# A change to a kernel

A Trainium2 kernel in raw Bass. Each change is traced through the code before it is run; then its result is given, and at the end why.

## The inputs

From the reference program:

~~~python
D_MODEL = 1024
BATCH = 1
SEQ = 512
DEPTH = 2
HEAD_DIM = 64
N_Q_HEADS = 12
N_KV_HEADS_A = 4
N_MEM_HEADS = 4
N_MEM = 256
MIX_WIDTH = (N_Q_HEADS + N_MEM_HEADS) * HEAD_DIM
W_IN_A = (N_Q_HEADS + 2 * N_KV_HEADS_A + N_MEM_HEADS) * HEAD_DIM
W_IN_B = (3 * N_Q_HEADS + N_MEM_HEADS) * HEAD_DIM
WINDOW = 128
BLOCK = 128
GRID_W = 64
NA_ROWS_MAX = 8
NA_COLS = 16
D_FF = -(-8 * D_MODEL // (3 * 256)) * 256
N_LAYERS_A = (DEPTH + 1) // 2
N_LAYERS_B = DEPTH // 2
EPS = 1e-6
NEG_INF = -1e30
N_META = 16
D_CONV = 512
CONV_A_WIDTH = 3
DN_HEADS = 4
DN_HEAD_DIM = 128
DN_DIM = DN_HEADS * DN_HEAD_DIM
DN_CONV_WIDTH = 4
DN_CHUNK = 64
D_MIX = D_CONV + DN_DIM
IN_DIM = 3 * D_CONV + 4 * DN_DIM + 2 * DN_HEADS
SWA_HEADS = 16
SWA_KV_HEADS = 4
SWA_HEAD_DIM = 64
SWA_WINDOW = 128
SWA_BLOCK = 128
D_FF_2 = 2816
FFN_CONV_WIDTH = 3
N_EVEN = (DEPTH + 1) // 2
N_ODD = DEPTH // 2
_drawn_inputs = setup_inputs
def setup_inputs(seed=0):
    out = dict(first_inputs(seed))
    for name, value in second_inputs(seed + 1).items():
        if name != "x":
            out[name + "_2"] = value
    return out
def setup_inputs(seed=0):
    import zlib
    import numpy as np
    out = dict(_drawn_inputs(seed))
    spreads = {}
    factors = {'norm_mix': 3.776,
     'norm_mem': 8.0,
     'sink_a': 78.351,
     'dn_norm_w_2': 3.446,
     'swa_q_norm_w_2': 8.0,
     'swa_k_norm_w_2': 8.0,
     'swa_sinks_2': 8.0}
    for name, (base, spread) in spreads.items():
        noise = np.random.default_rng([zlib.crc32(name.encode()), seed]).standard_normal(out[name].shape)
        drawn = base * np.exp(spread * noise) if base else spread * noise
        out[name] = __import__('jax').numpy.asarray(drawn.astype(out[name].dtype))
    for name, factor in factors.items():
        out[name] = (out[name] * factor).astype(out[name].dtype)
    return out
~~~

## The kernel

This version passes the check below. Parts that the changes do not touch are left out, as marked.

~~~python
import math
from contextlib import ExitStack, contextmanager
import concourse.bass as bass
from concourse import mybir
P = 128
D = 1024
DT = D // P
META = 16
SEQ = 512
TOK = META + SEQ
HALF = TOK // 2
MEM = 256
HD = 64
# ... lines 14 to 16 left out
UP, DOWN = DT, FF_J
EPS = 1e-6
NEG = -1e30
RING = 2
BANK = 512
KEY_STEP = P + META
# ... lines 23 to 25 left out
RPB_R, RPB_C, GRID = 15, 31, 64
# ... lines 27 to 31 left out
class Stage:
    def __init__(self, kind, slab0, pair0, tile0, tn0, ffn0, col0, h, blk=None, pre=None, post=None, to=None,
                 nf=None, nv=None, nt=None, blocks=None, bias=None, sink=None, qt=None, kt=None, group=None, y=None,
                 layer=None, conv=None, y2=None, what=None, n=None):
        self.kind, self.blk, self.layer = kind, blk, layer
        self.slab0, self.pair0 = slab0, pair0
        self.tile0, self.tn0, self.ffn0, self.col0 = tile0, tn0, ffn0, col0
        self.h, self.to, self.pre, self.post = h, to, pre, post
        self.nf, self.nv = nf, nv
        self.nt, self.blocks, self.bias, self.sink = nt, blocks, bias, sink
        self.qt, self.kt, self.group, self.y = qt, kt, group, y
        self.conv, self.y2, self.what, self.n = conv, y2, what, n
class Norm:
    def __init__(self, n, sq0, gain, blk, dual=False):
        self.n, self.sq0, self.gain, self.blk, self.dual = n, sq0, gain, blk, dual
def plan():
    out = []
    c = dict(slab=0, pair=0, tile=0, tn=0, ffn=0, col=0)
    kinds, norms = [], []
    side = [0]
    def slabs(n, size):
        kinds.extend([size] * n)
        c["slab"] += n
    def add(kind, **kw):
        kw.setdefault("h", side[0])
        out.append(Stage(kind, **{k + "0": v for k, v in c.items()}, **kw))
        return out[-1]
    def norm(gain, blk, dual=False):
# ... lines 60 to 62 left out
    def proj(nf, nv, blk):
        add("proj", nf=nf, nv=nv, blk=blk, pre=norms[-1])
        slabs(nf + nv, UP)
        c["col"] += 1
    def att(**kw):
        s = add("att", **kw)
        c["pair"] += kw["nt"] * len(kw["blocks"])
        c["tile"] += kw["nt"]
    def tail(gain, blk, layer, conv, following):
        up = norm(gain, blk)
        add("out", blk=blk, y2=conv and layer == 0, post=up, to=1 - side[0])
        slabs(DT, UP)
        side[0] = 1 - side[0]
        add("ffn", blk=blk, layer=layer, conv=conv, pre=up, post=following and norm(*following), to=side[0])
        for _ in range(FF_G):
# ... lines 78 to 81 left out
    add("memkv", pre=of_mem, post=norm(1, 1))
    slabs(8, UP)
    c["col"] += 1
    a_blocks = [dict(q=META + P * b, nq=P, keys=[(META + P * max(b - 1, 0), P * (min(b + 1, 3) - max(b - 1, 0) + 1))],
                     chunks=[(P * i, P, max(b - 1, 0) + i) for i in range(min(b + 1, 3) - max(b - 1, 0) + 1)],
                     bias=P if b == 0 else 0) for b in range(4)]
    n_blocks = [dict(q=META + P * b, nq=P, keys=[(META, SEQ)], chunks=[(P * i, P, i) for i in range(4)],
                     bias=(RPB_R // 2 - 1 - 2 * b) * GRID) for b in range(4)]
    m_blocks = [dict(q=META + P * b, nq=P, keys=[(0, MEM)], chunks=[(P * i, P, i) for i in range(2)], bias=0)
                for b in range(4)]
    s_blocks = [dict(q=0, nq=META, keys=[(P, META)], chunks=[(0, META, 4)], bias="meta"),
                dict(q=META, nq=P, keys=[(0, KEY_STEP)], chunks=[(0, P, 0), (P, META, 4)], bias="first")]
    for b in range(1, 4):
        s_blocks.append(dict(q=META + P * b, nq=P, keys=[(KEY_STEP * (b - 1), P + KEY_STEP)],
                             chunks=[(0, P, b - 1), (KEY_STEP, P, b), (P, META, 4)], bias="band"))
    proj(10, 2, 1)
    att(nt=6, blocks=a_blocks, bias="alibi", sink=0, qt=0, kt=6, group=3, y=0, layer=0)
    att(nt=2, blocks=m_blocks, bias=None, sink=None, qt=8, kt=0, group=1, y=6, layer=0)
    tail(2, 1, 0, False, (3, 1))
    proj(14, 6, 1)
    att(nt=6, blocks=n_blocks, bias="rpb", sink=None, qt=0, kt=6, group=1, y=0, layer=1)
    att(nt=2, blocks=m_blocks, bias=None, sink=None, qt=12, kt=0, group=1, y=6, layer=1)
    tail(4, 1, 1, False, (6, 2, True))
    add("even", pre=norms[-1])
    slabs(28, UP)
    c["col"] += 1
    add("tn", what="l2", n=8)
    c["tn"] += 8
    add("delta")
    add("tn", what="head", n=4)
# ... lines 112 to 118 stand in the diff
    return out, kinds
def delta_steps(n):
    levels = [s for s in range(1, LEVELS) if (1 << s) < n]
    pe = ["rows", "kk", "kq", "at"]
    dve = ["kc", "vc", "gb", "row", "dcol", "dlast", "dt", "dtm", "dl", "dlm", "a1", "a", "qk", "at",
           "x1", "x", "xt1", "xt"]
    pool = [("am", s) for s in levels]
    act = ["erow", "edec", "elast", "edt", "edl"]
    for s in levels:
# ... lines 128 to 134 left out
def build(nc, d):
# ... lines 136 to 140 left out
    with ctx:
        def sb(name, shape, dt=f32):
            return ctx.enter_context(nc.sbuf_tensor(name, shape, dt))
        def sem(name):
            return ctx.enter_context(nc.semaphore(name))
        x = sb("x", [P, DT, TOK])
        raw = sb("raw", [P, RING, DOWN * P])
        w_hi = sb("w_hi", [P, RING, DOWN * P], f32r)
        w_lo = sb("w_lo", [P, RING, DOWN * P], f32r)
        cst = sb("cst", [P, d["consts"].shape[1]])
        ident, ones, halves, tri = (cst[:, i * P:(i + 1) * P] for i in range(4))
# ... lines 152 to 163 left out
        dn_gain, q_gain, k_gain, eps_col = (vec[:, o + 60 + i:o + 61 + i] for i in range(4))
# ... lines 165 to 190 left out
        h_hi, h_lo, act_hi, act_lo, qk, val = [], [], [], [], [], []
# ... lines 192 to 215 left out
        sq = small("sq", [P, 2, TOK], f32, 4096)
# ... lines 217 to 220 left out
        root = small("root", [P, 2, TOK], f32, 4096 + 2 * TOK)
# ... lines 222 to 233 left out
        after_eq, before = (dn_cst[:, i * P:(i + 1) * P] for i in range(2))
# ... lines 235 to 243 left out
        ps = ctx.enter_context(nc.psum_tensor("ps", [P, 8 * BANK], f32))
        def bank(k):
            return ps[:, k * BANK:(k + 1) * BANK]
        def chunks(blk):
            return {0: [(0, 0, MEM)], 1: [(0, META, SEQ)], 2: [(0, 0, HALF), (BANK, HALF, HALF)]}[blk]
        def acc(s, blk):
            v = ps[:, s * 2 * BANK:(s + 1) * 2 * BANK]
            if blk == 2:
                return v.rearrange("p (c n) -> p c n", c=2)[:, :, 0:HALF]
            return v[:, 0:chunks(blk)[0][2]]
        def halves_of(t, blk):
            return t.rearrange("p (c n) -> p c n", c=2) if blk == 2 else t
        def span(blk):
            return slice(chunks(blk)[0][1], chunks(blk)[-1][1] + chunks(blk)[-1][2])
        def quad(k, n):
            return ps[:, k * BANK:k * BANK + DN_H * n].rearrange("p (h n) -> p h n", h=DN_H)
        def tn_segments(st):
            return {"l2": (qkv, [(0, 4, float(P) ** -0.5), (4, 4, 1.0)], 1.0),
                    "qk": (qk[st.h], [(0, 8, q_gain), (8, 2, k_gain)], 1.0 / HD),
                    "head": (qkv, [(8, 4, dn_gain)], 1.0 / P)}[st.what]
        mem_loaded, cst_loaded, loaded = sem("mem_loaded"), sem("cst_loaded"), sem("loaded")
        raw_full = [sem(f"raw_full{s}") for s in range(RING)]
        hi_done, lo_done, pe_done = sem("hi_done"), sem("lo_done"), sem("pe_done")
        acc_free = [sem(f"acc_free{s}") for s in range(RING)]
# ... lines 268 to 282 left out
        tn_sq, tn_ms, tn_rt, tn_r, tn_out = (sem(n) for n in ("tn_sq", "tn_ms", "tn_rt", "tn_r", "tn_out"))
# ... lines 284 to 289 left out
        COLS = {0: [(0, P), (P, P)], 1: [(META + P * b, P) for b in range(4)],
# ... lines 291 to 334 left out
        def _(sp):
# ... lines 336 to 399 left out
            for s in range(RING):
                sp.wait_ge(acc_free[s], n_slabs // 2)
# ... lines 402 to 404 left out
        def _(pool):
# ... lines 406 to 410 left out
            def stream(upto):
                nonlocal at
                upto = min(upto, n_slabs)
                while at < upto:
# ... lines 415 to 418 left out
                    with pool.Fori(0, (end - at) // 2) as i:
                        for s in range(RING):
                            split_lo(i + q0, s, size)
                    at = end
            def prepare(st):
                nb = len(st.blocks)
                t = slice(0, TOK) if st.bias == "band" else slice(META, TOK)
                def split(hi, lo, src, done):
                    nc.gpsimd.tensor_copy(hi, src).then_inc(hi_staged, 1)
                    pool.wait_ge(hi_staged, done)
                    return nc.gpsimd.tensor_tensor(lo, src, hi.bitcast(f32), ALU.subtract)
# ... lines 430 to 432 left out
                def stage_q(i):
                    read_before(i, s_done)
                    split(q_hi[:, i % 2, t], q_lo[:, i % 2, t], qk[st.h][:, st.qt + i, t], 2 * (i + st.tile0) + 1)
                def stage_k(i):
                    if st.bias == "band":
                        at = i // st.group + st.kt
                        keys = qk[st.h][:, at, META:TOK].rearrange("p (b n) -> p b n", n=P)
                        meta = qk[st.h][:, at, 0:META].unsqueeze(1).to_broadcast([P, 4, META])
                        hi, lo = (k[:, i % 2, :].rearrange("p (b n) -> p b n", n=KEY_STEP) for k in (k_hi, k_lo))
                        nc.gpsimd.tensor_copy(hi[:, :, P:KEY_STEP], meta)
                        nc.gpsimd.tensor_copy(hi[:, :, 0:P], keys).then_inc(hi_staged, 1)
                        pool.wait_ge(hi_staged, 2 * (i + st.tile0) + 2)
                        nc.gpsimd.tensor_tensor(lo[:, :, P:KEY_STEP], meta, hi[:, :, P:KEY_STEP].bitcast(f32),
                                                ALU.subtract)
                        nc.gpsimd.tensor_tensor(lo[:, :, 0:P], keys, hi[:, :, 0:P].bitcast(f32),
                                                ALU.subtract).then_inc(qk_staged, 1)
                        return
                    if st.bias is None:
                        src, kt = mk[:, st.layer, i, :], slice(0, MEM)
                    else:
                        src, kt = qk[st.h][:, i // st.group + st.kt, t], t
                    split(k_hi[:, i % 2, kt], k_lo[:, i % 2, kt], src, 2 * (i + st.tile0) + 2).then_inc(qk_staged, 1)
                def stage_v(i):
                    read_before(i, pv_done)
                    if st.bias is None:
# ... lines 458 to 460 left out
                    n = 2 if st.bias is None else 4
                    last = nc.gpsimd.tensor_copy(v_st[:, i % 2, 0:n, :], src)
                    if st.bias == "band":
# ... lines 464 to 466 left out
                def mask(i):
                    if st.bias != "rpb":
# ... lines 469 to 471 left out
                    for h in range(2):
                        nc.gpsimd.tensor_tensor(
                            bias_sb[:, i % 2, h, :].rearrange("p (r c) -> p r c", c=GRID), rpb_raw[:, h, :, ::-1],
                            grid_mask.unsqueeze(1).to_broadcast([P, RPB_R - 1, GRID]), ALU.add)\
                            .then_inc(rpb_masked, 1)
                return [stage_q, stage_k, stage_v, mask]
            def attend(st, nxt, nv):
                nb = len(st.blocks)
                def y_lo(i, b):
                    c = st.blocks[b]
                    q = slice(c["q"], c["q"] + c["nq"])
                    k = i * nb + (b + st.pair0)
                    pool.wait_ge(y_hi_ready, k + 1)
                    nc.gpsimd.tensor_tensor(h_lo[st.h][:, st.y + i, q], y_sb[:, (i * nb + b) % 2, 0:c["nq"]],
                                            h_hi[st.h][:, st.y + i, q].bitcast(f32), ALU.subtract)\
# ... lines 487 to 496 stand in the diff
                    for s in range(RING):
                        pool.wait_ge(acc_free[s], st.slab0 // 2)
                    chores[2](0)
                    stream(st.slab0 + 2)
                def tile(i, chores, tile0):
                    for b in range(nb):
                        if b < 4 and chores:
                            chores[b](tile0)
# ... lines 505 to 515 left out
            def gated_split(st):
                pool.wait_ge(ba_done, 1)
                for s in range(RING):
                    pool.wait_ge(acc_free[s], st.slab0 // 2)
                for m in range(4):
                    nc.gpsimd.tensor_copy(h_hi[st.h][:, m, :], conv_y[:, m, :]).then_inc(gated_hi, 1)
                    pool.wait_ge(gated_hi, m + 1)
                    nc.gpsimd.tensor_tensor(h_lo[st.h][:, m, :], conv_y[:, m, :], h_hi[st.h][:, m, :].bitcast(f32),
                                            ALU.subtract).then_inc(gated_lo, 1)
            def head_split(st):
                for j in range(4):
                    pool.wait_ge(head_hi, j + 1)
                    nc.gpsimd.tensor_tensor(h_lo[st.h][:, 4 + j, :], normed_o[:, j % 2, :],
                                            h_hi[st.h][:, 4 + j, :].bitcast(f32), ALU.subtract).then_inc(head_lo, 1)
# ... lines 530 to 543 left out
            for n, st in enumerate(stages):
                if st.kind == "tn" and st.what == "l2":
                    stream(st.slab0)
                    gated_split(st)
                    stream(st.slab0 + 2)
                if st.kind == "delta":
                    delta()
                if st.kind == "tn" and st.what == "head":
                    head_split(st)
                if st.kind == "proj":
                    stream(st.slab0 + st.nf + st.nv)
                if st.kind == "att":
                    nxt = stages[n + 1] if stages[n + 1].kind == "att" else None
                    before = next(t for t in reversed(stages[:n]) if t.kind in ("proj", "att"))
                    attend(st, nxt, before.nv)
            stream(n_slabs)
        @block.scalar
        def _(act):
            def split_hi(q, s, size=UP):
                if isinstance(q, int) and 2 * q + s >= n_slabs:
                    return
                act.wait_ge(raw_full[s], 16 * q + 16)
                if not (isinstance(q, int) and q == 0):
                    act.wait_ge(pe_done, 2 * q + s - 1)
                nc.scalar.activation(w_hi[:, s, 0:size * P], raw[:, s, 0:size * P], ACT.Copy).then_inc(hi_done, 1)
# ... lines 569 to 589 left out
            def split_ahead(q0, n, size=UP):
                with act.Fori(0, n) as i:
                    for s in range(RING):
                        split_hi(i + (q0 + 1), s, size)
            def split_and_round(q0, nm, to, size, last):
                for k in range(DT):
                    i, s = k // 2, k % 2
                    split_hi(q0 + 1 + i, s, size if i < DT // 2 - 1 else last)
                    act.wait_ge(acc_free[s], q0 + 1 + i)
                    round_tile(nm, x, h_hi[to], k)
                    square(nm, x, k)
            def root_mean(nm):
                act.wait_ge(ssq_done, nm.n + 1)
                if nm.dual:
# ... lines 604 to 606 left out
                    nc.scalar.activation(rstd_f[:, SEQ_T], rstd_f[:, SEQ_T], ACT.Exp, scale=-0.5).then_inc(f_root, 1)
# ... lines 608 to 611 left out
                    nc.scalar.activation(rstd[:, :], rstd[:, :], ACT.Exp, scale=-0.5).then_inc(f_rstd, 1)
                    return
                t = span(nm.blk)
                nc.scalar.activation(halves_of(rstd[:, t], nm.blk), acc(2, nm.blk), ACT.Ln, scale=1.0 / D,
                                     bias=eps_col).then_inc(ln_ready, 1)
                act.wait_ge(ln_ready, nm.n + 1)
                nc.scalar.activation(rstd[:, t], rstd[:, t], ACT.Exp, scale=-0.5).then_inc(rstd_ready, 1)
            def first_pair(st, table=None):
                q0 = st.slab0 // 2
                split_hi(q0 + 1, 0)
                root_mean(st.pre)
                if table:
                    act.preload_act_table_set(table)
                split_hi(q0 + 1, 1)
# ... lines 626 to 700 left out
            def ffn(st):
                g0 = st.ffn0 * FF_T
                t = span(st.blk)
                for g in range(FF_G):
                    q0 = (st.slab0 + g * (2 * FF_J + DT)) // 2
                    def body(j, ahead):
                        done = j + g0 + g * FF_J
                        split_hi(j + q0 + 1, 0, ahead)
                        if isinstance(j, int) and j == 0 and g == 0:
                            root_mean(st.pre)
# ... lines 711 to 713 left out
                        else:
                            act.wait_ge(acc_free[0], j + q0 + 1)
                        nc.scalar.activation(acc(2, st.blk), acc(2, st.blk), ACT.Silu).then_inc(silu_ready, 1)
                        split_hi(j + q0 + 1, 1, ahead)
                        act.wait_ge(acc_free[1], j + q0 + 1)
                        nc.scalar.activation(halves_of(act_hi[st.h][:, j, t], st.blk), acc(3, st.blk), ACT.Copy)\
# ... lines 720 to 726 left out
                    if g == FF_G - 1 and st.post:
                        split_and_round(q0 + FF_J, st.post, st.to, DOWN, UP)
                    else:
                        split_ahead(q0 + FF_J, DT // 2 - 1, DOWN)
                        for s in range(RING):
                            split_hi(q0 + FF_J + DT // 2, s)
            def even(st):
                q0 = st.slab0 // 2
                first_pair(st, SILU_SET)
                split_ahead(q0 + 1, 5)
                with act.Fori(0, 6) as i:
                    for s in range(RING):
                        split_hi(i + (q0 + 7), s)
                    for s in range(RING):
                        act.wait_ge(ev_conv, 2 * i + s + 1)
                        nc.scalar.activation(qkv[:, 2 * i + s, :], conv[:, s, :], ACT.Silu).then_inc(ev_silu, 1)
                with act.Fori(0, 2) as i:
                    for s in range(RING):
                        split_hi(i + (q0 + 13), s)
                    for s in range(RING):
                        act.wait_ge(acc_free[s], i + (q0 + 13))
                        nc.scalar.activation(zed[:, 2 * i + s, :], zed[:, 2 * i + s, :], ACT.Silu)
                act.preload_act_table_set(ROOT_SET)
                act.wait_ge(ba_dve, 4)
                nc.scalar.activation(dn_s[:, 1, :, :], ba[:, :, 0:DN_H], ACT.Exp, scale=-1.0).then_inc(ba_act, 1)
                nc.scalar.activation(dn_s[:, 3, :, :], dn_s[:, 2, :, :], ACT.Exp).then_inc(ba_act, 1)
# ... lines 753 to 758 stand in the diff
                for start, n, _ in segs:
                    def body(i):
                        for s in range(RING):
                            nc.scalar.activation(sq[:, s, :], buf[:, 2 * i + s + start, :], ACT.Square)\
                                .then_inc(tn_sq, 1)
                        for s in range(RING):
                            j = 2 * i + s + done
                            act.wait_ge(tn_ms, j + 1)
                            if not isinstance(j, int) or j >= 2:
                                act.wait_ge(tn_out, j - 1)
                            nc.scalar.activation(halves_of(root[:, s, :], 2), acc(2 + s, 2), ACT.Ln, scale=scale,
                                                 bias=eps_col).then_inc(tn_rt, 1)
                        for s in range(RING):
                            act.wait_ge(tn_rt, 2 * i + s + done + 1)
                            nc.scalar.activation(root[:, s, :], root[:, s, :], ACT.Exp, scale=-0.5).then_inc(tn_r, 1)
                        if st.what == "head":
                            for s in range(RING):
                                act.wait_ge(head_ready, 2 * i + s + 1)
                                nc.scalar.activation(h_hi[st.h][:, 4 + 2 * i + s, :], normed_o[:, s, :], ACT.Copy)\
# ... lines 778 to 786 stand in the diff
                    done += n
            def delta():
                def chunk(c, n):
                    levels = delta_steps(n)[0]
                    def need(which, name):
                        act.wait_ge((None, d_pe, d_dve, d_act, d_pool)[which], dn_at(which, c, name))
                    need(2, "dlast")
                    nc.scalar.activation(erow[:, :, 0:n], row[:, :, 0:n], ACT.Exp).then_inc(d_act, 1)
                    nc.scalar.activation(edec[0:n, :], dcol[0:n, :], ACT.Exp).then_inc(d_act, 1)
                    nc.scalar.activation(elast[0:n, :], dlast[0:n, :], ACT.Exp).then_inc(d_act, 1)
                    need(2, "dtm")
                    nc.scalar.activation(dt_[0:n, :, 0:n], dt_[0:n, :, 0:n], ACT.Exp).then_inc(d_act, 1)
                    need(2, "dlm")
                    nc.scalar.activation(dl_[0:n, :, 0:n], dl_[0:n, :, 0:n], ACT.Exp).then_inc(d_act, 1)
                    for s in levels:
                        need(1, ("z", s))
                        nc.scalar.activation(z_m[0:n, :, 0:n], quad(4, n)[0:n], ACT.Copy).then_inc(d_act, 1)
                    need(1, "vn")
                    nc.scalar.activation(v_new[0:n, :, :], quad(5, P)[0:n], ACT.Copy).then_inc(d_act, 1)
                chunk(0, META)
                with act.Fori(1, 5) as c:
                    chunk(c, P)
            for st in stages:
                if st.kind == "memkv":
# ... lines 811 to 817 stand in the diff
                    attend(st)
                elif st.kind == "ffn":
                    ffn(st)
                elif st.kind == "even":
                    even(st)
                elif st.kind == "tn":
                    tile_norm(st)
                elif st.kind == "delta":
                    delta()
        @block.tensor
        def _(pe):
            def begin(q, s):
                pe.wait_ge(lo_done, 2 * q + s + 1)
                if not isinstance(q, int) or q >= 1:
                    pe.wait_ge(acc_free[s], q)
            def slab(q, s, blk, hi, lo, nb=UP, made=None, at=0):
                begin(q, s)
                for k in range(nb):
                    if made is not None:
                        pe.wait_ge(made, at + k + 1)
                    wk = slice(k * P, (k + 1) * P)
                    for w, a in ((w_hi, hi), (w_hi, lo), (w_lo, hi)):
                        for po, to, n in chunks(blk):
                            last = nc.tensor.matmul(
                                ps[:, s * 2 * BANK + po:s * 2 * BANK + po + n], w[:, s, wk], a[:, k, to:to + n],
                                start=(k == 0 and w is w_hi and a is hi), stop=(k == nb - 1 and w is w_lo))
                last.then_inc(pe_done, 1)
            def slab_tokens(q, s, toks, hi, lo):
                begin(q, s)
                for j, (t0, n) in enumerate(toks):
                    out = ps[0:n, s * 2 * BANK + j * P:s * 2 * BANK + (j + 1) * P]
                    for k in range(DT):
                        wk = slice(k * P, (k + 1) * P)
                        for w, a in ((w_hi, hi), (w_hi, lo), (w_lo, hi)):
                            last = nc.tensor.matmul(out, a[:, k, t0:t0 + n], w[:, s, wk],
                                                    start=(k == 0 and w is w_hi and a is hi),
                                                    stop=(k == DT - 1 and w is w_lo))
                last.then_inc(pe_done, 1)
            def sum_squares(nm):
                pe.wait_ge(sq_added, nm.sq0 + DT * (1 + nm.dual))
                for po, to, n in chunks(nm.blk):
                    last = nc.tensor.matmul(ps[:, 4 * BANK + po:4 * BANK + po + n], ones,
                                            (sq_sum_f if nm.dual else sq_sum)[:, to:to + n], start=True, stop=True)
                if nm.dual:
                    last = nc.tensor.matmul(bank(6), ones, sq_sum[:, SEQ_T], start=True, stop=True)
                last.then_inc(ssq_done, 1)
            def turn_root(st):
                pe.wait_ge(rstd_ready, st.pre.n + 1)
                for j, (t0, n) in enumerate(COLS[st.pre.blk]):
# ... lines 867 to 869 left out
            def first_pair(st, blk, hi, lo, cols=True):
                q0 = st.slab0 // 2
                slab(q0, 0, blk, hi, lo, made=h_ready, at=DT * st.pre.n)
                sum_squares(st.pre)
                slab(q0, 1, blk, hi, lo)
                if cols:
                    turn_root(st)
            def many(q0, n, blk, hi, lo, **kw):
                with pe.Fori(0, n) as i:
                    for s in range(RING):
                        slab(i + q0, s, blk, hi, lo, **kw)
            def memkv(st):
                pe.wait_ge(cst_loaded, 16)
                for layer in range(2):
                    q = st.slab0 // 2 + 2 * layer
                    if layer == 0:
                        first_pair(st, 0, mem_hi, mem_lo)
                    for s in range(RING * (layer == 1)):
# ... lines 888 to 894 stand in the diff
                toks = [(META + P * b, P) for b in range(4)] + [(0, META)] * (st.blk == 2)
                q0 = (st.slab0 + st.nf) // 2
                if st.nv == 2:
                    for s in range(RING):
                        slab_tokens(q0, s, toks, hi, lo)
                else:
                    with pe.Fori(0, st.nv // 2) as i:
                        for s in range(RING):
                            slab_tokens(i + q0, s, toks, hi, lo)
            def attend(st):
# ... lines 905 to 919 left out
                def turn(p):
                    for h in range(2):
# ... lines 922 to 925 left out
                        for j, (col, n, _) in enumerate(p.c["chunks"]):
# ... lines 927 to 930 left out
                def values(p):
# ... lines 932 to 936 left out
                    cs = p.c["chunks"]
                    pe.wait_ge(pt_ready, 2 * p.count + 2)
                    for j, (_, n, vb) in enumerate(cs):
# ... lines 940 to 953 left out
                for s in range(RING):
                    pe.wait_ge(acc_free[s], st.slab0 // 2)
                if st.bias == "band":
# ... lines 957 to 965 left out
            def ffn(st):
                hi, lo, a_hi, a_lo = h_hi[st.h], h_lo[st.h], act_hi[st.h], act_lo[st.h]
                for g in range(FF_G):
                    q0 = (st.slab0 + g * (2 * FF_J + DT)) // 2
                    if g == 0:
                        first_pair(st, st.blk, hi, lo, cols=False)
                    many(q0 + (g == 0), FF_J - (g == 0), st.blk, hi, lo)
                    for s in range(RING):
                        slab(q0 + FF_J, s, st.blk, a_hi, a_lo, nb=DOWN, made=act_ready,
                             at=st.ffn0 * FF_T + g * FF_J)
                    many(q0 + FF_J + 1, DT // 2 - 1, st.blk, a_hi, a_lo, nb=DOWN)
            def even(st):
                hi, lo = h_hi[st.h], h_lo[st.h]
                first_pair(st, 2, hi, lo)
                many(st.slab0 // 2 + 1, 13, 2, hi, lo)
                pe.wait_ge(ba_dve, 2)
                for c in range(5):
                    n, t0 = (META, 0) if c == 0 else (P, META + P * (c - 1))
                    for k in range(DT):
                        for w, a in ((w_ba_hi, hi), (w_ba_hi, lo), (w_ba_lo, hi)):
                            last = nc.tensor.matmul(bank(4)[0:n, 8 * c:8 * c + 8], a[:, k, t0:t0 + n], w[:, k, :],
                                                    start=(k == 0 and w is w_ba_hi and a is hi),
                                                    stop=(k == DT - 1 and w is w_ba_lo))
                last.then_inc(ba_done, 1)
# ... lines 990 to 996 stand in the diff
                    with pe.Fori(0, n // 2) as i:
                        for s in range(RING):
# ... lines 999 to 1005 stand in the diff
                def chunk(c, n):
                    levels = delta_steps(n)[0]
                    t0 = 0 if isinstance(c, int) else P * c + (META - P)
                    def need(which, name):
                        pe.wait_ge((None, d_pe, d_dve, d_act, d_pool)[which], dn_at(which, c, name))
                    def heads(out, lhs, rhs, inc=True, start=True, stop=True):
                        for h in range(DN_H):
                            last = nc.tensor.matmul(out[:, h, :], lhs(h), rhs(h), start=start, stop=stop)
# ... lines 1014 to 1055 left out
            for st in stages:
# ... lines 1057 to 1062 left out
                elif st.kind == "out":
# ... lines 1064 to 1068 left out
                    many(st.slab0 // 2, DT // 2, st.blk, h_hi[st.h], h_lo[st.h])
# ... lines 1070 to 1078 left out
        def _(dve):
# ... lines 1080 to 1085 left out
            def loop(first, end):
                settle()
                with dve.Fori(first, end) as i:
                    yield i
                    settle()
            def wait(sem_, value):
                settle()
                dve.wait_ge(sem_, value)
            def stt(*a, **kw):
                settle()
                busy[0] = True
                return nc.vector.scalar_tensor_tensor(*a, **kw)
# ... lines 1098 to 1121 left out
            def ended(q, s):
                wait(pe_done, 2 * q + s + 1)
            def clear_sum(nm):
                if nm.n:
                    wait(ssq_done, nm.n)
                fill(sq_sum[:, span(1 if nm.dual else nm.blk)], 0.0)
# ... lines 1128 to 1130 left out
            def rest_of_tile(nm, src, hi, lo, k):
                wait(h_hi_ready, DT * nm.n + k + 1)
                g = gains[:, nm.gain, k:k + 1]
                if not nm.dual:
                    t = span(nm.blk)
                    stt(lo[:, k, t], src[:, k, t], g, hi[:, k, t].bitcast(f32), ALU.mult, ALU.subtract)\
                        .then_inc(h_ready, 1)
                    return
                stt(lo[:, k, META_T], src[:, k, META_T], g, hi[:, k, META_T].bitcast(f32), ALU.mult, ALU.subtract)
                stt(lo[:, k, SEQ_T], src[:, k, SEQ_T], gain_both[:, k:k + 1], hi[:, k, SEQ_T].bitcast(f32),
                    ALU.mult, ALU.subtract).then_inc(h_ready, 1)
            def add_square(nm, k):
                n, blk = nm.sq0 + k * (1 + nm.dual), 1 if nm.dual else nm.blk
                sums = halves_of(sq_sum[:, span(blk)], blk)
                wait(sq_ready, n + 1)
                tt(sums, sums, acc(2 + n % 2, blk), ALU.add).then_inc(sq_added, 1)
                if nm.dual:
                    wait(sq_ready, n + 2)
                    tt(sq_sum_f[:, META_T], sq_sum_f[:, META_T], bank(7)[:, 0:META], ALU.add)
                    tt(sq_sum_f[:, SEQ_T], sq_sum_f[:, SEQ_T], acc(3, 1), ALU.add).then_inc(sq_added, 1)
            def scaled(out, src, nm):
                return tt(out, src, halves_of(rstd[:, span(nm.blk)], nm.blk), ALU.mult)
            def root_cols(st):
                wait(col_done, st.col0 + 1)
                copy(rstd_col[:, 0:2 if st.pre.blk == 0 else 4],
                     col_bank[:, 0:2 if st.pre.blk == 0 else 4, 0])
                if st.pre.blk == 2:
                    copy(rstd_col[0:META, 4:5], col_bank[0:META, 4, 0:1])
            def memkv(st):
                wait(mem_loaded, 16 * N_FIRST)
                tt(gain_both[:, :], gains[:, 5, :], gains[:, 6, :], ALU.mult)
                clear_sum(st.pre)
                for k in range(DT):
                    rest_of_tile(st.pre, mem_in, mem_hi, mem_lo, k)
                for k in range(DT):
                    add_square(st.pre, k)
                wait(rstd_ready, st.pre.n + 1)
                for k in range(DT):
                    layer, s = k // 4, k % 2
                    ended(st.slab0 // 2 + k // 2, s)
                    if k % 4 < 2:
                        scaled(mk[:, layer, s, :], acc(s, 0), st.pre).then_inc(acc_free[s], 1)
                    else:
                        if k == 2:
                            root_cols(st)
                        tt(mv[:, layer, :, s * P:(s + 1) * P], acc(s, 0).rearrange("p (b n) -> p b n", b=2),
                           rstd_col[:, 0:2].unsqueeze(2).to_broadcast([P, 2, P]), ALU.mult).then_inc(acc_free[s], 1)
                    if k == 0:
                        clear_sum(st.post)
                        wait(loaded, 16 * N_LOADS)
                    rest_of_tile(st.post, x, h_hi[st.h], h_lo[st.h], k)
                    add_square(st.post, k)
# ... lines 1183 to 1195 stand in the diff
                        val[st.h][:, 0:4, bass.ds((2 * i + s) * P, P)],
                        bank(2 * s).rearrange("p (b n) -> p b n", b=4),
                        rstd_col[:, 0:4].unsqueeze(2).to_broadcast([P, 4, P]), ALU.mult)
                    if st.blk == 2:
                        last = tt(val[st.h][0:META, 4, bass.ds((2 * i + s) * P, P)], bank(2 * s + 1)[0:META, 0:P],
# ... lines 1201 to 1208 stand in the diff
                            v_tile(i, s)
            def attend(st):
                scale = HD ** -0.5
                def bias(p):
                    c = p.c
                    if st.bias in ("alibi", "rpb"):
                        return bias_sb[:, p.tile_slot, :, c["bias"]:c["bias"] + p.n]
                    m = {"meta": meta_mask, "first": first_mask, "band": band_mask}[c["bias"]]
                    return m.unsqueeze(1).to_broadcast([p.nq, 2, p.n])
                def scores(p):
                    if p.b == 0 and st.bias == "alibi":
                        wait(alibi_full, 16 * p.tile + 16)
                    if p.b == 0 and st.bias == "rpb":
# ... lines 1222 to 1229 left out
                    src = ps[0:p.nq, 2 * p.slot * BANK:2 * (p.slot + 1) * BANK]\
                        .rearrange("p (h n) -> p h n", h=2)[:, :, 0:p.n]
                    if st.bias is None:
                        ts(out, src, scale, None, ALU.mult).then_inc(s_read, 1)
                    else:
                        stt(out, src, scale, bias(p), ALU.mult, ALU.add).then_inc(s_read, 1)
# ... lines 1236 to 1253 left out
                over_pairs(loop, st, step)
# ... lines 1255 to 1258 left out
            def residual(q0, blk, nm, to):
                def add(m, i, s):
                    ended(i + q0, s)
                    xm = halves_of(x[:, m, span(blk)], blk)
                    tt(xm, xm, acc(s, blk), ALU.add).then_inc(acc_free[s], 1)
                if nm is None:
                    with loop(0, DT // 2) as i:
                        for s in range(RING):
                            add(2 * i + s, i, s)
                    return
                clear_sum(nm)
                for m in range(DT):
                    add(m, m // 2, m % 2)
                    rest_of_tile(nm, x, h_hi[to], h_lo[to], m)
                    add_square(nm, m)
            def ffn(st):
                t = span(st.blk)
                turned, prod_ps = acc(2, st.blk), acc(3, st.blk)
                if st.conv:
                    fill(padded[:, 0, 0:3], 0.0)
                wait(rstd_ready, st.pre.n + 1)
                for g in range(FF_G):
                    q0 = (st.slab0 + g * (2 * FF_J + DT)) // 2
                    def body(j):
                        done = j + st.ffn0 * FF_T + g * FF_J
                        ended(j + q0, 0)
                        if st.conv:
# ... lines 1286 to 1288 left out
                            scaled(shifted(2), acc(0, 2), st.pre).then_inc(acc_free[0], 1)
                            ts(turned, shifted(2), w[2], None, ALU.mult)
                            stt(turned, shifted(1), w[1], turned, ALU.mult, ALU.add)
                            stt(turned, shifted(0), w[0], turned, ALU.mult, ALU.add).then_inc(gate_ready, 1)
                        else:
                            scaled(turned, acc(0, st.blk), st.pre).then_inc(acc_free[0], 1)
# ... lines 1295 to 1297 left out
                        tt(prod_ps, halves_of(gated[:, t], st.blk), acc(1, st.blk), ALU.mult)\
                            .then_inc(acc_free[1], 1)
                        wait(act_hi_ready, done + 1)
                        tt(halves_of(act_lo[st.h][:, j, t], st.blk), prod_ps,
                           halves_of(act_hi[st.h][:, j, t].bitcast(f32), st.blk), ALU.subtract).then_inc(act_ready, 1)
# ... lines 1303 to 1318 left out
            def even(st):
# ... lines 1320 to 1333 left out
                with loop(0, 4) as i:
                    ended(i + q0, 0)
                    tt(halves_of(prod[:, :], 2), acc(0, 2), halves_of(rstd_sq[:, :], 2), ALU.mult)\
                        .then_inc(acc_free[0], 1)
                    wait(acc_free[0], i + q0 + 1)
                    ended(i + q0, 1)
                    tt(halves_of(padded[:, 0, 3:3 + TOK], 2), halves_of(prod[:, :], 2), acc(1, 2),
                                            ALU.mult).then_inc(acc_free[1], 1)
                    wait(acc_free[1], i + q0 + 1)
# ... lines 1343 to 1345 left out
                with loop(0, 2) as i:
                    for s in range(RING):
                        ended(i + (q0 + 4), s)
                        v = halves_of(conv_y[:, 2 * i + s, :], 2)
                        tt(v, v, acc(s, 2), ALU.mult).then_inc(acc_free[s], 1)
                def conv_tile(i):
                    for s in range(RING):
                        ended(i + (q0 + 6), s)
                        scaled(halves_of(padded[:, s, 3:3 + TOK], 2), acc(s, 2), st.pre)\
                            .then_inc(acc_free[s], 1)
                        wait(acc_free[s], i + (q0 + 7))
# ... lines 1357 to 1361 left out
                for j in range(4):
                    ended(q0 + 12 + j // 2, j % 2)
                    scaled(halves_of(zed[:, j, :], 2), acc(j % 2, 2), st.pre).then_inc(acc_free[j % 2], 1)
# ... lines 1365 to 1375 left out
                tt(dn_s[:, 0, :, :], ba[:, :, DN_H:8],
                                        dt_bias.unsqueeze(1).to_broadcast([P, 5, DN_H]), ALU.add).then_inc(head_step, 1)
# ... lines 1378 to 1381 left out
                stt(dn_s[:, 3, :, :], dn_s[:, 0, :, :], 0.0, dn_s[:, 3, :, :], ALU.max,
                                               ALU.add).then_inc(head_step, 1)
                ts(dn_s[:, 1, :, :], dn_s[:, 1, :, :], 1.0, None, ALU.add).then_inc(head_step, 1)
# ... lines 1385 to 1390 left out
            def tile_norm(st):
                buf, segs, _ = tn_segments(st)
                done = st.tn0
                for start, n, gain in segs:
                    def body(i):
                        for s in range(RING):
                            j = 2 * i + s + done
                            wait(tn_r, j + 1)
                            tile = buf[:, 2 * i + s + start, :]
                            if st.what != "head":
                                stt(tile, tile, gain, root[:, s, :], ALU.mult, ALU.mult)\
                                    .then_inc(tn_out, 1)
# ... lines 1403 to 1405 left out
                            stt(normed_o[:, s, :], tile, gain, root[:, s, :], ALU.mult, ALU.mult)\
                                .then_inc(tn_out, 1)
# ... lines 1408 to 1415 left out
            def delta():
                def chunk(c, n):
# ... lines 1418 to 1442 left out
                    tt(dt_[sq4], dt_[sq4], all_heads(after_eq), ALU.add).then_inc(d_dve, 1)
                    tt(dl_[sq4], per_token(dcol[0:n, :], n), row[sq4], ALU.subtract).then_inc(d_dve, 1)
                    need(2, "dl")
                    tt(dl_[sq4], dl_[sq4], all_heads(before), ALU.add).then_inc(d_dve, 1)
# ... lines 1447 to 1481 left out
                    tt(state[:, :, :], state[:, :, :], quad(4, P), ALU.add).then_inc(d_dve, 1)
                    copy(qkv[:, 8:12, tok], quad(6, n)).then_inc(d_dve, 1)
                wait(tn_out, 8)
# ... lines 1485 to 1546 left out
        both = np.stack([gate, val], 1).reshape(FF_G, 2 * FF_J, P, DT * P)
# ... lines 1548 to 1556 left out
        both, dn = ffn_slabs(up, down)
# ... lines 1558 to 1600 left out
~~~

## The check

Each version is built for the chip and then run in the instruction-level simulator with its race detector on. The run must end, and the outputs must be finite and agree with the reference within bounds. A version can fail by a data race, a semaphore race, a deadlock, NaN or inf, wrong values, a read of memory that it has not written, or a refusal by the build. The simulator fills memory that was never written with NaN and refuses most reads of bytes that still belong to an earlier tile.

## Change 1, to the kernel above

~~~diff
--- before.py
+++ after.py
@@ -112,7 +112,7 @@
     c["tn"] += 4
     tail(7, 2, 0, True, (8, 2))
     proj(10, 2, 2)
-    add("tn", what="qk", n=10)
+    out[-1].what = "qk"
     c["tn"] += 10
     att(nt=8, blocks=s_blocks, bias="band", sink=1, qt=0, kt=8, group=4, y=0, layer=3)
     tail(9, 2, 1, True, None)
@@ -487,10 +487,11 @@
                         .then_inc(y_lo_ready, 1)
                 chores = prepare(st)
                 if nv:
-                    for s in range(RING):
-                        pool.wait_ge(acc_free[s], (st.slab0 - nv) // 2)
                     if st.bias == "band":
                         pool.wait_ge(tn_out, st.tn0)
+                    else:
+                        for s in range(RING):
+                            pool.wait_ge(acc_free[s], (st.slab0 - nv) // 2)
                     chores[0](0)
                     chores[1](0)
                     chores[3](0)
@@ -753,6 +754,26 @@
                 nc.scalar.activation(ea[:, :], a_log, ACT.Exp).then_inc(ba_act, 1)
                 act.wait_ge(ba_act, 2)
                 nc.scalar.activation(dn_s[:, 3, :, :], dn_s[:, 3, :, :], ACT.Ln, bias=1.0).then_inc(ba_act, 1)
+            def heads_norm(st):
+                _, _, scale = tn_segments(st)
+                q0 = st.slab0 // 2
+                def pair(i):
+                    j = 2 * i + st.tn0
+                    for s in range(RING):
+                        act.wait_ge(acc_free[s], i + q0 + 1)
+                        nc.scalar.activation(sq[:, s, :], qk[st.h][:, 2 * i + s, :], ACT.Square).then_inc(tn_sq, 1)
+                    split_hi(i + (q0 + 2), 0)
+                    for s in range(RING):
+                        act.wait_ge(tn_ms, j + s + 1)
+                        act.wait_ge(tn_out, j + s - 1)
+                        nc.scalar.activation(halves_of(root[:, s, :], 2), acc(2 + s, 2), ACT.Ln, scale=scale,
+                                             bias=eps_col).then_inc(tn_rt, 1)
+                    for s in range(RING):
+                        act.wait_ge(tn_rt, j + s + 1)
+                        nc.scalar.activation(root[:, s, :], root[:, s, :], ACT.Exp, scale=-0.5).then_inc(tn_r, 1)
+                    split_hi(i + (q0 + 2), 1)
+                for i in range(st.nf // 2):
+                    pair(i)
             def tile_norm(st):
                 buf, segs, scale = tn_segments(st)
                 done = st.tn0
@@ -778,9 +799,6 @@
                                     .then_inc(head_hi, 1)
                     if st.what == "l2":
                         act.wait_ge(ev_silu, 12)
-                    if st.what == "qk":
-                        for s in range(RING):
-                            act.wait_ge(acc_free[s], st.slab0 // 2)
                     if st.what == "head":
                         act.wait_ge(d_dve, dn_prev(2, 5))
                     peeled(act.Fori, n // 2, body)
@@ -811,7 +829,10 @@
                     memkv(st)
                 elif st.kind == "proj":
                     first_pair(st)
-                    split_ahead(st.slab0 // 2 + 1, (st.nf + st.nv) // 2 - 1)
+                    if st.what == "qk":
+                        heads_norm(st)
+                    else:
+                        split_ahead(st.slab0 // 2 + 1, (st.nf + st.nv) // 2 - 1)
                 elif st.kind == "out":
                     split_and_round(st.slab0 // 2, st.post, st.to, UP, UP)
                 elif st.kind == "att":
@@ -888,7 +909,29 @@
                         slab(q, s, 0, mem_hi, mem_lo)
                     for s in range(RING):
                         slab_tokens(q + 1, s, [(0, P), (P, P)], mem_hi, mem_lo)
+            def mean_squares(st, i):
+                for s in range(RING):
+                    pe.wait_ge(tn_sq, st.tn0 + 2 * i + s + 1)
+                    for po, to, m in chunks(2):
+                        last = nc.tensor.matmul(ps[:, (4 + 2 * s) * BANK + po:(4 + 2 * s) * BANK + po + m],
+                                                halves, sq[:, s, to:to + m], start=True, stop=True)
+                    last.then_inc(tn_ms, 1)
+            def proj_heads(st):
+                hi, lo = h_hi[st.h], h_lo[st.h]
+                first_pair(st, st.blk, hi, lo)
+                q0, n = st.slab0 // 2, st.nf // 2
+                toks = COLS[2]
+                for i in range(1, n):
+                    slab(q0 + i, 0, st.blk, hi, lo)
+                    mean_squares(st, i - 1)
+                    slab(q0 + i, 1, st.blk, hi, lo)
+                slab_tokens(q0 + n, 0, toks, hi, lo)
+                mean_squares(st, n - 1)
+                slab_tokens(q0 + n, 1, toks, hi, lo)
             def proj(st):
+                if st.what == "qk":
+                    proj_heads(st)
+                    return
                 hi, lo = h_hi[st.h], h_lo[st.h]
                 first_pair(st, st.blk, hi, lo)
                 many(st.slab0 // 2 + 1, st.nf // 2 - 1, st.blk, hi, lo)
@@ -990,7 +1033,6 @@
             def tile_norm(st):
                 buf, segs, _ = tn_segments(st)
                 done = st.tn0
-                matrix = halves if st.what == "qk" else ones
                 if st.what == "l2":
                     pe.wait_ge(ba_dve, 4)
                 for _, n, _ in segs:
@@ -999,7 +1041,7 @@
                             pe.wait_ge(tn_sq, 2 * i + s + done + 1)
                             for po, to, m in chunks(2):
                                 last = nc.tensor.matmul(ps[:, (4 + 2 * s) * BANK + po:(4 + 2 * s) * BANK + po + m],
-                                                        matrix, sq[:, s, to:to + m], start=True, stop=True)
+                                                        ones, sq[:, s, to:to + m], start=True, stop=True)
                             last.then_inc(tn_ms, 1)
                     done += n
             def delta():
@@ -1183,13 +1225,30 @@
             def proj(st):
                 q0 = st.slab0 // 2
                 wait(rstd_ready, st.pre.n + 1)
-                with loop(0, st.nf // 2) as i:
+                def f_tile(i, s):
+                    ended(i + q0, s)
+                    scaled(halves_of(qk[st.h][:, 2 * i + s, span(st.blk)], st.blk), acc(s, st.blk), st.pre)\
+                        .then_inc(acc_free[s], 1)
+                def norm_pair(i):
                     for s in range(RING):
-                        ended(i + q0, s)
-                        scaled(halves_of(qk[st.h][:, 2 * i + s, span(st.blk)], st.blk), acc(s, st.blk), st.pre)\
-                            .then_inc(acc_free[s], 1)
+                        j = 2 * i + s
+                        tile, g = qk[st.h][:, j, :], next(g for a, n, g in tn_segments(st)[1] if a <= j < a + n)
+                        wait(tn_r, st.tn0 + j + 1)
+                        stt(tile, tile, g, root[:, s, :], ALU.mult, ALU.mult).then_inc(tn_out, 1)
+                if st.what == "qk":
+                    for i in range(st.nf // 2):
+                        f_tile(i, 0)
+                        if i:
+                            norm_pair(i - 1)
+                        else:
+                            root_cols(st)
+                        f_tile(i, 1)
+                else:
+                    with loop(0, st.nf // 2) as i:
+                        for s in range(RING):
+                            f_tile(i, s)
+                    root_cols(st)
                 q1 = q0 + st.nf // 2
-                root_cols(st)
                 def v_tile(i, s):
                     ended(i + q1, s)
                     last = tt(
@@ -1201,8 +1260,10 @@
                                   rstd_col[0:META, 4:5].to_broadcast([META, P]), ALU.mult)
                     last.then_inc(acc_free[s], 1)
                 if st.nv == 2:
-                    for s in range(RING):
-                        v_tile(0, s)
+                    v_tile(0, 0)
+                    if st.what == "qk":
+                        norm_pair(st.nf // 2 - 1)
+                    v_tile(0, 1)
                 else:
                     with loop(0, st.nv // 2) as i:
                         for s in range(RING):
~~~

### Trace

1. Hunks in order.
- plan: the separate `tn` stage "qk" goes. The `proj` stage gets `what = "qk"`, and `c["tn"] += 10` stays.
- Pool attend: the band case keeps only `tn_out >= st.tn0`; the others keep the `acc_free` wait.
- ACT: `heads_norm` is new (sq, root, banks 4 to 7; tn_sq, tn_ms, tn_out, tn_rt, tn_r, weight splits). The "qk" wait leaves `tile_norm`, and the dispatch changes.
- PE: `mean_squares` and `proj_heads` are new; `tile_norm` uses `ones` only.
- DVE: `f_tile` and `norm_pair` are new, `root_cols` moves earlier, and the norm of pair 4 falls between the two v tiles.

2. Counters. "l2" adds 8 and "head" adds 4, so the proj stage is created with tn0 = 12. `c["tn"] += 10` runs before `att`, so that stage has tn0 = 22. `out[-1]` is the proj stage, because `slabs` and `c["col"]` append no Stage. Here nf = 10 and nv = 2, six slab pairs q0..q0+5.

3. Are the weight splits the same set? Old: `split_ahead(q0 + 1, 5)` split pairs q0+2..q0+6. New: `pair(i)`, i = 0..4, splits `i + (q0 + 2)`, again q0+2..q0+6, slot 0 before slot 1. Thus hi_done keeps its order and Pool's stream meets the same counts.

4. Does the interleaving close a cycle? First trip:
- DVE does f(0,0), root_cols, f(0,1), then f(1,0).
- ACT pair(0) waits acc_free[0] and acc_free[1] >= q0+1, squares tiles 0 and 1 (tn_sq 13, 14), and `split_hi(q0+2, 0)` waits pe_done >= 2q0+3, which is slab(q0+1,0).
- PE runs that slab after acc_free[0] >= q0+1. Its hi weights were split in `first_pair`. Then mean_squares(0) meets tn_sq 13 and 14.
- ACT takes Ln after tn_ms, then Exp, giving tn_r 13 and 14. Then `split_hi(q0+2, 1)` waits pe_done >= 2q0+4, slab(q0+1,1), whose weights were split in `first_pair` too.
- DVE norm_pair(0) meets tn_r 13 and 14, then f(1,1) needs pe_done 2q0+4.
No wait points forward.

5. Middle trip, i = 2. ACT needs acc_free[1] >= q0+3 from f(2,1), which follows norm_pair(1). That needs tn_r 16, which pair(1) gave before its last split. split_hi(q0+4,0) needs slab(q0+3,0), whose hi part came from pair(1) and which waits for acc_free[0] >= q0+3. PE's mean_squares(2) stands after that slab. The trip closes.

6. Last trip, i = 4. ACT waits for f(4,0) and f(4,1), squares tiles 8 and 9, and split_hi(q0+6,0) needs pe_done 2q0+11, slab_tokens(q0+5,0). Its weights came from pair(3). mean_squares(4) follows, ACT gives tn_r 22, then waits pe_done 2q0+12 for the last token slab. PE needs acc_free[1] >= q0+5 from f(4,1), already met. DVE does v(0,0), norm_pair(4), v(0,1) without needing anything ACT does after tn_r 22. There is no deadlock here.

7. Reuse of sq. Pair i+1 writes `sq[:, s, :]`; PE's last read is in mean_squares(i), and ACT waited `tn_ms >= j + s + 1` for both slots in pair i. Pair 0 follows the head norm, whose tn_ms waits stood on this same engine.

8. Reuse of root. `act.wait_ge(tn_out, j + s - 1)` asks for 11 and 12 at pair 0, and 13 and 14 at pair 1. Overwriting slot s needs norm number j+s-2 finished, which is count j+s-1. Exact. Exp reads Ln's result only after tn_rt j+s+1, as a same-engine read needs.

9. Does the in-place norm of qk collide with the square's read? The norm waits tn_r, which comes after tn_rt, tn_ms and tn_sq for that tile, so the read is complete. The square itself waits acc_free[s] >= i+q0+1, raised by the f_tile that wrote it. DVE's own read after write goes through `stt`, which calls `settle()`.

10. PSUM. Projection slabs use banks 0 to 3, mean_squares 4,5 for s = 0 and 6,7 for s = 1. Its earlier users: sum_squares data in 4,5 is read by ACT's root_mean, and `ln_ready` is waited for before any tn_sq. mean_squares(i) over ACT's Ln reads of pair i-1: ACT waits tn_rt before pair i's squares, so tn_sq carries the order. The PSUM page's rule about two engines on a bank is kept for these.

11. What of col_bank? PE turns rstd into it and DVE's root_cols reads it. Its bank is in omitted lines. In banks 6 or 7: root_cols precedes f(0,1), whose `ended` settles, whose acc_free[1] lets ACT square tile 1, whose tn_sq 14 lets PE write 6,7. Ordered. In banks 4 or 5: mean_squares(0) with s = 0 needs only tn_sq 13, reachable from f(0,0), before root_cols, so that would be open.

12. Evidence on the bank: in memkv, root_cols runs at k == 2, while ACT's squares of the following norm, blk 1, land in banks 4 and 6 (`acc(2 + n % 2, blk)`). That leaves 5 or 7 as natural places. The move of root_cols to just before f(0,1) fits bank 7. The printed lines do not settle it.

13. Pool's dropped wait. tn_out 22 is raised by norm_pair(4), after every f_tile and after v(0,0), so it covers the old wait for projection tiles on qk. stage_q and stage_k read normalised tiles. Staging while PE still runs the last token slab is the overlap that layer 0's attention has too, with its wait at `(st.slab0 - nv) // 2`. stage_v keeps its own wait on `acc_free[s] >= st.slab0 // 2`.

14. Attention's first PE writes wait acc_free[s] >= slab0//2. acc_free[1] comes from v(0,1), after norm_pair(4), so ACT's Ln reads of 4 to 7 are finished.

15. Operands. Gains: j 0..7 take q_gain, 8 and 9 k_gain. Scale is 1/HD with `halves`, as before. `toks = COLS[2]`: its entry is cut off, but root_cols takes meta from column 4, matching four blocks then (0, META). The v order agrees.

16. sq and root are `small` buffers at byte or word offsets in a shared area, and are now live while rstd, rstd_col and h are. The overlaid neighbours are not printed. ffn's DVE temporaries are finished before acc_free[0] reaches q0+1, because DVE settles at its waits.

17. Weighing. All counts and orders that can be traced close. The riskiest access is PE's mean_squares(0) over banks 4 to 7 beside DVE's root_cols read; `f_tile(0, 1)` after `root_cols(st)` closes it for banks 6 and 7. The residual risks are col_bank's place and the small-area overlay. The forecast is a pass, with a data race as the alternative.

Verdict before the run: it passes the check (chance of passing: 77 in 100).

### Result

The version passed the check. It also gave the right result on a Trainium2 chip.

## Why change 1 passed

A near version failed with a data race:

~~~text
PsumBankConflict: PSUM bank conflict (core 0): PE WRITE(ps) and the earlier DVE READ(ps) both use PSUM bank 7, partitions 0-31, and nothing orders them: the earlier instruction is DVE instruction #1229 and engine PE is only synchronized with DVE instructions through #1227.
Prior Instruction I-16556 : DVE TensorCopy out=[dt.float32@rstd_col_set+4:[[8, 16], [1, 1]]] in=[dt.float32@ps_set+3916:[[4096, 16], [1, 1]]] 
[cut]
~~~

From that version to this one:

~~~diff
--- before.py
+++ after.py
@@ -1241,4 +1241,6 @@
                         if i:
                             norm_pair(i - 1)
+                        else:
+                            root_cols(st)
                         f_tile(i, 1)
                 else:
@@ -1246,6 +1248,6 @@
                         for s in range(RING):
                             f_tile(i, s)
+                    root_cols(st)
                 q1 = q0 + st.nf // 2
-                root_cols(st)
                 def v_tile(i, s):
                     ended(i + q1, s)
~~~

The place where it could most easily have broken is PSUM bank 7, which holds `col_bank`. The message reads `ps` at 3916, inside bank 7 (3584 to 4095), and stores to `rstd_col`. That fits the META copy at the end of `root_cols`. `mean_squares` with s = 1 writes banks 6 and 7.

The kernel now calls `root_cols(st)` before `f_tile(0, 1)`. The `ended` call in that tile goes through `wait` to `settle()`, then `scaled` raises `acc_free[1]`. ACT waits for it before squaring tile 1 and raising `tn_sq`, and PE waits for that before writing bank 7. So both copies are ordered before the write.

The near version copied after the whole loop. Its PE was synchronized through DVE #1227 and the read was #1229. That fits the last `f_tile` followed by two copies, so the write is likely `mean_squares(st, n - 1)`, slot 1. Its 264 columns in bank 7 end at 3848, below 3916. The PSUM page's bank-by-quadrant rule and the message decide this, not shared bytes.

The other counts close: `tn_out` 11 and 12 guard `root` at pair 0, and `tn_out` 22 lets Pool stage normalised heads.

The trace in hindsight. The forecast was right. Step 11 decided it: it traced `root_cols`, `f_tile(0, 1)`, `acc_free[1]`, `tn_sq` 14 and the write to banks 6 and 7. Steps 11 and 12 left the bank of `col_bank` open because its line is left out, and inferred bank 7 only from placement; the near version's message settles bank 7, so the bank 4 or 5 case falls away. Step 16 rested on unprinted overlays of the `small` buffers; the simulator run found no race there. Step 15 rested on the cut-off `COLS[2]`; the passing values agree with it.

To carry over. When new matmuls are interleaved into a projection, check each pending read from a bank they write, whatever its columns, and find the semaphore increment, on that read or on a later compute instruction or drain of its engine, which the matmul's chain of waits includes.
